# Two transformer layers: stick-breaking then top-k sparse attention, each with MLP

A Trainium2 kernel in raw Bass, and a series of changes to it. Each change is traced through the code, then its result is given.

The SP queue streams weight pieces of 1024 columns into a four-slot ring, raw. For each piece the scalar engine copies raw into w_hi in float32r, the vector engine writes the remainder into w_lo, and PE consumes the piece; `raw_full`, `hi_ready`, `lo_ready` and `piece_used` count these steps. The residual xres stays in SBUF, and each norm is built from a gained hi/lo copy in xg, squares in conv, group sums in gates and a PE average that feeds a square root and a reciprocal. Layer 0 runs eight head pairs of twelve pieces each, with the scalar engine, the vector engine and PE placing their attention steps at fixed slots e. Output projections and the MLP loops follow the same slot scheme, and layer 1 adds an indexer with top-k selection before its attention.

## The inputs

The reference program's inputs, by name, type and shape:

~~~text
x: float32 [1, 256, 2048]
attn_norm_g: float32 [2, 2048]
ffn_norm_g: float32 [2, 2048]
sb_w_qkv: float32 [1, 2048, 6144]
sb_w_o: float32 [1, 2048, 2048]
dsa_w_in: float32 [1, 2048, 5264]
dsa_q_norm_g: float32 [1, 128]
dsa_k_norm_g: float32 [1, 128]
dsa_ik_norm_g: float32 [1, 128]
dsa_w_o: float32 [1, 2048, 2048]
ffn_w_up: float32 [2, 2048, 11264]
ffn_conv_w: float32 [2, 3, 11264]
ffn_conv_b: float32 [2, 11264]
ffn_w_down: float32 [2, 5632, 2048]
~~~

## The kernel

This version passes the check below. Parts that the changes do not touch are left out, as marked.

~~~python
from contextlib import ExitStack
import numpy as np
import concourse.bass as bass
from concourse import mybir
F32 = mybir.dt.float32
F32R = mybir.dt.float32r
ALU = mybir.AluOpType
ACT = mybir.ActivationFunctionType
AX = mybir.AxisListType
P = 128
D = 2048
T = 256
KT = D // P
FF = 5632
FT = FF // P
NH = 16
PAIRS = NH // 2
KVH = 4
TOPK = min(256, T // 4)
TOPK_STEPS = 2 * (2 + 2 * (TOPK // 8) - 1 + 8)
EPS = 1e-6
ATT_SCALE = float(P) ** -0.5
WI_SCALE = float(P) ** -0.5 * float(NH) ** -0.5
BIG = 1e30
PIECE = 1024
RING = 4
QKV0 = PAIRS * 12
WO = 4 * 8
UPG = FF // 512
UP = UPG * 16
DN = 4 * (FT // 2)
# ... lines 32 to 38 left out
BASE_WO = (QKV0, L1_Q + 4 * PAIRS)
NPIECES = BASE_WO[1] + WO + UP + DN
GROUPS = 4 + 2 * UPG + 4
V_GAIN = 0
V_CONV = 4 * KT
V_DSA = V_CONV + 2 * UPG * 32
NV = V_DSA + 3
C_TRI, C_ONE, C_AVG, C_ID, C_SBM, C_CM, C_COS, C_SIN = 0, 128, 256, 384, 512, 640, 1024, 1280
NC = 1536
def build(nc, x_in, w_all, vecs_in, consts_in, out):
    with ExitStack() as ctx:
        def sb(name, shape, dt=F32, to=ctx):
            return to.enter_context(nc.sbuf_tensor(name, shape, dt))
        def sem(name):
            return ctx.enter_context(nc.semaphore(name))
        psum = ctx.enter_context(nc.psum_tensor("psum", [P, 8, 512], F32))
        raw = sb("raw", [P, RING, PIECE])
        w_hi = sb("w_hi", [P, RING, PIECE], F32R)
        w_lo = sb("w_lo", [P, RING, PIECE], F32R)
        xres = sb("xres", [P, KT, T])
        xg = sb("xg", [P, KT, 2 * T], F32R)
        vecs = sb("vecs", [P, NV + 1])
        avg_d = sb("avg_d", [P, P])
        rs = sb("rs", [P, T + 2])
        part = sb("part", [P, 4, T])
# ... lines 64 to 69 left out
        att = sb("att", [P, NH, 2 * T], F32R, att_ctx)
        cst = sb("cst", [P, NC], F32, att_ctx)
        idr = sb("idr", [P, P], F32R, att_ctx)
        with ExitStack() as l0:
# ... lines 74 to 115 left out
        rope_c = sb("rope_c", [P, 3, T], F32, l1)
        rope_s = sb("rope_s", [P, 3, T], F32, l1)
        wi_t = sb("wi_t", [P, T], F32, l1)
        wi_s = sb("wi_s", [P, 2, NH], F32, l1)
        rcs = sb("rcs", [P, 2], F32, l1)
        raw_full = [sem(f"raw_full{s}") for s in range(RING)]
        hi_ready, lo_ready, piece_used = sem("hi_ready"), sem("lo_ready"), sem("piece_used")
        gains_in, vecs_in_s, avg_in, cst_in = sem("gains_loaded"), sem("vecs_loaded"), sem("avg_loaded"), sem("cst_loaded")
        x_loaded = [sem(f"x_loaded{g}") for g in range(4)]
        stored, pads_zero, ones_set, cst_again = sem("stored"), sem("pads_zero"), sem("ones_set"), sem("cst_again")
        acc_free, b_copied = sem("acc_free"), sem("b_copied")
        x_ready, sq_ready, sqsum_ready = sem("x_ready"), sem("sq_ready"), sem("sqsum_ready")
        xhi_ready, xg_ready = sem("xhi_ready"), sem("xg_ready")
        stat_ready, root_ready, rs_ready = sem("stat_ready"), sem("root_ready"), sem("rs_ready")
        rsq_ready, id_ready = sem("rsq_ready"), sem("id_ready")
        ub_copied, up_scaled, tap0, tap1, tap2 = sem("ub_copied"), sem("up_scaled"), sem("tap0"), sem("tap1"), sem("tap2")
        silu_ready, gated, h_hi, h_ready = sem("silu_ready"), sem("gated"), sem("h_hi"), sem("h_ready")
        qb_copied, kb_copied, q_sum, k_sum = sem("qb_copied"), sem("kb_copied"), sem("q_sum"), sem("k_sum")
        q_scaled, k_scaled, q_hi, k_hi = sem("q_scaled"), sem("k_scaled"), sem("q_hi"), sem("k_hi")
        q_ready, k_ready, v_hi, v_ready = sem("q_ready"), sem("k_ready"), sem("v_hi"), sem("v_ready")
        sp_sum, sp_hi, aw_exp, aw_hi = sem("sp_sum"), sem("sp_hi"), sem("aw_exp"), sem("aw_hi")
        z_ready, az_ready, e_ready, l_ready, sp_ready = (sem(n) for n in ("z_ready", "az_ready", "e_ready", "l_ready", "sp_ready"))
        la_ready, a_ready, o_ready = sem("la_ready"), sem("a_ready"), sem("o_ready")
        att_hi, att_ready = sem("att_hi"), sem("att_ready")
        v1_ready, vcur_ready = sem("v1_ready"), sem("vcur_ready")
        tables_ready = sem("tables_ready")
        wi_copied, wi_sum, wi_turned, rcs_s, wis_ready = (sem(n) for n in ("wi_copied", "wi_sum", "wi_turned", "rcs_s", "wis_ready"))
        rb_copied, rb_sum, rb_u, rb_sq = sem("rb_copied"), sem("rb_sum"), sem("rb_u"), sem("rb_sq")
        ms_ready, ln_ready, rsn_ready = sem("ms_ready"), sem("ln_ready"), sem("rsn_ready")
        terms, roped, qr_ready = sem("terms"), sem("roped"), sem("qr_ready")
        lg_ready, rl_ready, sc_half, sc_ready = sem("lg_ready"), sem("rl_ready"), sem("sc_half"), sem("sc_ready")
        topk_s = sem("topk_step")
        s_ready, mx_ready, nm_ready, p_ready, rc_ready, pn_ready = (sem(n) for n in ("s_ready", "mx_ready", "nm_ready", "p_ready", "rc_ready", "pn_ready"))
        tr_ready, pt_ready, av_ready = sem("tr_ready"), sem("pt_ready"), sem("av_ready")
        wg = w_all.rearrange("n p k -> p n k")
        tri, neg_one = cst[:, C_TRI:C_TRI + P], cst[:, C_ONE:C_ONE + P]
        avg_h, ident = cst[:, C_AVG:C_AVG + P], cst[:, C_ID:C_ID + P]
        cmask = cst[:, C_CM:C_CM + 384]
        cos_t, sin_t = cst[:, C_COS:C_COS + T], cst[:, C_SIN:C_SIN + T]
        THREE = ((0, 0), (0, 1), (1, 0))
        at, width = (0, 128), (128, 256)
        def f32(ap):
            return ap.bitcast(F32)
        def gain(m, tile):
            return vecs[:, bass.ds(V_GAIN + m * KT + tile, 1)]
        def times(i, n):
            return 0 if i is None else i * n
        block = ctx.enter_context(nc.Block())
        @block.sync
        def _(sp_q):
            for n in range(RING):
                sp_q.dma_start(raw[:, n, :], wg[:, n, :]).then_inc(raw_full[n], 16)
            loops = (NPIECES - RING) // RING
            with sp_q.Fori(0, loops) as i:
                for s in range(RING):
                    sp_q.wait_ge(lo_ready, i * RING + s + 1)
                    sp_q.dma_start(raw[:, s, :], wg[:, bass.ds(i * RING + RING + s, 1), :]).then_inc(raw_full[s], 16)
            for n in range(RING * (loops + 1), NPIECES):
                sp_q.wait_ge(lo_ready, n - RING + 1)
                sp_q.dma_start(raw[:, n % RING, :], wg[:, n, :]).then_inc(raw_full[n % RING], 16)
        @block.gpsimd
        def _(pool):
            for g in range(1, 4):
                pool.dma_start(xres[:, 4 * g:4 * g + 4, :], x_in[:, 4 * g:4 * g + 4, :]).then_inc(x_loaded[g], 16)
            pool.dma_start(avg_d[:, :], consts_in[:, NC:NC + P]).then_inc(avg_in, 16)
            pool.dma_start(cst[:, :], consts_in[:, 0:NC]).then_inc(cst_in, 16)
            pool.dma_start(vecs[:, V_CONV:], vecs_in[:, V_CONV:]).then_inc(vecs_in_s, 16)
            pool.memset(upad[:, :, 0:2], 0.0).then_inc(pads_zero, 1)
            for g in range(4):
                pool.wait_ge(x_ready, 12 + g + 1)
                pool.dma_start(out[:, 4 * g:4 * g + 4, :], xres[:, 4 * g:4 * g + 4, :]).then_inc(stored, 16)
            pool.wait_ge(stored, 64)
        @block.scalar
        def _(act):
            def split(c, i=None, per=0):
                if c >= NPIECES:
                    return
                act.wait_ge(raw_full[c % RING], times(i, 16 * per // RING) + 16 * (c // RING + 1))
                if c >= RING or i is not None:
                    act.wait_ge(piece_used, times(i, per) + c - RING + 1)
                act.copy(w_hi[:, c % RING, :], raw[:, c % RING, :]).then_inc(hi_ready, 1)
            def norm(m, g):
                n = 4 * m + g
                if m == 0:
                    split(g)
                    act.wait_ge(x_loaded[g], 16)
                else:
                    act.wait_ge(x_ready, n - 4 + 1)
                for k in range(4):
                    act.activation(xg[:, 4 * g + k, 0:T], xres[:, 4 * g + k, :], ACT.Copy, scale=gain(m, 4 * g + k)).then_inc(xhi_ready, 1)
                if not (m == 0 and g == 0):
                    act.wait_ge(sqsum_ready, n)
                act.activation(conv[:, :, :], xres[:, 4 * g:4 * g + 4, :], ACT.Square).then_inc(sq_ready, 1)
            def root(m, bank):
                act.wait_ge(stat_ready, m + 1)
                act.activation(rs[:, :], psum[:, bank, 0:T + 2], ACT.Sqrt, bias=eps_ap).then_inc(root_ready, 1)
            def copy_b(group, bank0, last_piece):
                act.wait_ge(piece_used, last_piece + 1)
                if group:
                    act.wait_ge(x_ready, group)
                act.copy(part[:, :, :], psum[:, bank0:bank0 + 4, T:2 * T]).then_inc(b_copied, 1)
            def out_groups(base, per, m, e0=0, tail=None, head=None):
                for g in range(4):
                    for e in range(e0 if g == 0 else 0, per):
                        if head and g == 0:
                            head(e)
                        split(base + g * per + e + RING)
                        if tail and g == 0:
                            tail(e)
                        if g and e == 0 and m < 4:
                            norm(m, g - 1)
                    copy_b(4 * (m - 1) + g, 4 * (g % 2), base + g * per + per - 1)
            eps_ap = vecs[:, NV:NV + 1]
            act.dma_start(vecs[:, 0:V_CONV], vecs_in[:, 0:V_CONV]).then_inc(gains_in, 16)
            act.dma_start(xres[:, 0:4, :], x_in[:, 0:4, :]).then_inc(x_loaded[0], 16)
            act.preload_act_table_set("natural_log_exp_and_others")
            for g in range(4):
                if g == 0:
                    act.wait_ge(gains_in, 16)
                norm(0, g)
            def l0_ab(j):
                act.wait_ge(la_ready, j + 1)
                if not isinstance(j, int) or j > 0:
                    act.wait_ge(a_ready, j)
                act.activation(aw[:, :, :], psum[:, 5:7, 0:384], ACT.Exp).then_inc(aw_exp, 1)
                act.wait_ge(aw_exp, j + 1)
                if not isinstance(j, int) or j > 0:
                    act.wait_ge(o_ready, j)
                act.copy(aw_hl[:, :, 0, :], aw[:, :, :]).then_inc(aw_hi, 1)
            def l0_out(j):
                act.wait_ge(o_ready, j + 1)
                act.copy(att[:, bass.ds(2 * j, 2), 0:T], psum[:, 7, :].rearrange("p (h t) -> p h t", h=2)).then_inc(att_hi, 1)
            def l0_pair(j, i, per, first):
                for e in range(12):
                    n0 = 12 * j
                    if e != 7:
                        split((0 if i is not None else n0) + e + RING, i, per)
                    if e == 1 and not first:
                        l0_ab(j - 1)
                    if e == 2 and first:
                        act.wait_ge(vecs_in_s, 16)
                        root(0, 7)
                        act.preload_act_table_set("natural_log_exp_and_others")
                    if e == 3 and not first:
                        l0_out(j - 1)
                    if e == 3:
                        act.wait_ge(piece_used, n0 + 4)
                        if not first:
                            act.wait_ge(q_ready, j)
                        act.copy(tq[:, :, :], psum[:, 0:2, T:2 * T]).then_inc(qb_copied, 1)
                    if e == 7:
                        act.wait_ge(piece_used, n0 + 8)
                        if not first:
                            act.wait_ge(k_ready, j)
                        act.copy(tk[:, :, :], psum[:, 2:4, T:2 * T]).then_inc(kb_copied, 1)
                        split((0 if i is not None else n0) + e + RING, i, per)
                    for at_e, scaled, src, dst, done in ((4, q_scaled, q0, q_hl, q_hi), (8, k_scaled, k0, k_hl, k_hi)):
                        if e == at_e:
                            act.wait_ge(scaled, j + 1)
                            if not first:
                                act.wait_ge(z_ready, j)
                            act.copy(dst[:, :, 0, :], src[:, :, :]).then_inc(done, 1)
                    if e == 9:
                        act.wait_ge(z_ready, j + 1)
                        if not first:
                            act.wait_ge(sp_sum, j)
                        act.activation(az[:, :, :], psum[:, 5:7, 0:384], ACT.Abs).then_inc(az_ready, 1)
                        act.wait_ge(az_ready, j + 1)
                        act.activation(az[:, :, :], az[:, :, :], ACT.Exp, scale=-1.0).then_inc(e_ready, 1)
                        act.wait_ge(e_ready, j + 1)
                        act.activation(az[:, :, :], az[:, :, :], ACT.Ln, bias=1.0).then_inc(l_ready, 1)
                    if e == 11:
                        act.wait_ge(sp_sum, j + 1)
                        if not first:
                            act.wait_ge(la_ready, j)
                        act.copy(sp_hl[:, :, 0, :], sp[:, :, :]).then_inc(sp_hi, 1)
                        act.wait_ge(piece_used, n0 + 12)
                        if not first:
                            act.wait_ge(o_ready, j)
                        act.wait_ge(rs_ready, 1)
                        for st in range(2):
                            last = act.activation(v_hl[:, st, 0, :], psum[:, 4, st * T:(st + 1) * T], ACT.Copy, scale=rs[:, T + st:T + st + 1])
                        last.then_inc(v_hi, 1)
            act.wait_ge(cst_in, 16)
            act.copy(idr[:, :], ident)
            act.copy(tri_r[:, :], tri)
            act.copy(neg_r[:, :], neg_one)
            act.copy(sbm_r[:, :], cst[:, C_SBM:C_SBM + P]).then_inc(id_ready, 1)
            l0_pair(0, None, 0, True)
            with act.Fori(1, PAIRS) as i:
                l0_pair(i, i, 12, False)
            def l0_tail(e):
                if e == 1:
                    l0_ab(PAIRS - 1)
                if e == 3:
                    l0_out(PAIRS - 1)
            out_groups(BASE_WO[0], 8, 1, 0, l0_tail)
            def conv_scalars(layer, i, val, k, j):
                return vecs[:, bass.ds(V_CONV + layer * UPG * 32 + times(i, 32) + val * 16 + k * 4 + j, 1)]
            def up_slot(layer, i, e, base):
                val = int(e >= 15)
                u = 2 * UPG * layer + 2 * i + val
                f = UPG * layer + i
                if e in (7, 15):
                    act.wait_ge(piece_used, base + 16 * i + e + 1)
                    act.copy(part[:, :, :], psum[:, 4 * val:4 * val + 4, T:2 * T]).then_inc(ub_copied, 1)
                if e in (8, 16):
                    act.wait_ge(up_scaled, u + 1)
                    for k in range(4):
                        last = act.activation(conv[:, k, :], upad[:, k, 0:T], ACT.Identity,
                                              scale=conv_scalars(layer, i, val, k, 0), bias=conv_scalars(layer, i, val, k, 3))
                    last.then_inc(tap0, 1)
                if e == 10:
                    act.wait_ge(tap2, u + 1)
                    act.activation(gates[:, :, :], conv[:, :, :], ACT.Silu).then_inc(silu_ready, 1)
                if e == 19:
                    act.wait_ge(gated, f + 1)
                    act.copy(hid[:, bass.ds(4 * i, 4), 0:T], gates[:, :, :]).then_inc(h_hi, 1)
            def mlp_layer(layer):
                base = BASE_WO[layer] + WO
                m = 1 + 2 * layer
                for e in range(7):
                    split(base + e + RING)
                    if e == 0:
                        norm(m, 3)
                    if e == 4:
                        root(m, 4)
                        act.preload_act_table_set("silu_and_others")
                with act.Fori(0, UPG) as i:
                    for e in range(7, 23):
                        split(base + e + RING, i, 16)
                        up_slot(layer, i, e, base)
                out_groups(base + UP, FT // 2, 2 + 2 * layer, 7)
            mlp_layer(0)
            act.dma_start(cst[:, :], consts_in[:, 0:NC]).then_inc(cst_again, 16)
            def evac(B, bank0, nh, last_piece, nb):
                act.wait_ge(piece_used, last_piece + 1)
                if not (isinstance(B, int) and B == 0):
                    act.wait_ge(qr_ready, B)
                act.copy(tu[:, 0:nh, :], psum[:, bank0:bank0 + nh, T:2 * T]).then_inc(rb_copied, 1)
                if nb is not None:
                    act.wait_ge(rb_u, nb + 1)
                    act.activation(usq[:, 0:nh, :], tu[:, 0:nh, :], ACT.Square).then_inc(rb_sq, 1)
            def norm_scale(nh, nb):
# ... lines 360 to 363 left out
            def relu(t):
                act.wait_ge(lg_ready, t + 1)
                act.wait_ge(sc_ready, t + 1)
                act.activation(rl[:, :, :], psum[:, 6:8, 0:384], ACT.Relu).then_inc(rl_ready, 1)
# ... lines 368 to 375 left out
            def prt_copy(t):
                act.wait_ge(tr_ready, t + 1)
                act.copy(prt[:, :, :], psum[:, 6:8, 0:384]).then_inc(pt_ready, 1)
            def out_hi(t):
                act.wait_ge(av_ready, t + 1)
                act.copy(att[:, bass.ds(2 * t, 2), 0:T], psum[:, 4, :].rearrange("p (h t) -> p h t", h=2)).then_inc(att_hi, 1)
            def set_v(g):
                act.copy(v_cur[:, :, :], v_all[:, :, bass.ds(g * P, P)]).then_inc(vcur_ready, 1)
            for e in range(4):
                split(L1_QI0 + e + RING)
                if e == 0:
                    norm(2, 3)
                    act.wait_ge(cst_again, 16)
                    act.copy(idr[:, :], ident).then_inc(id_ready, 1)
            evac(0, 0, 2, L1_QI0 + 3, None)
            for e in range(4):
                split(L1_KI + e + RING)
                if e == 0:
                    root(2, 4)
                    act.preload_act_table_set("natural_log_exp_and_others")
                if e == 1:
                    evac(1, 2, 1, L1_KI + 1, 0)
            act.wait_ge(piece_used, L1_KI + 4)
            act.copy(wi_t[:, :], psum[:, 3, T:2 * T]).then_inc(wi_copied, 1)
            def block1(B, i, per, par, nb, prev_norm, t_relu, t_soft, t_av, base, v_g=None):
                for e in range(4):
# ... lines 402 to 405 left out
                    if e == 0 and t_relu is not None:
                        relu(t_relu)
                    split(base + e + RING, i, per)
                    if e == 1 and prev_norm is not None:
                        norm_scale(prev_norm[1], prev_norm[0])
# ... lines 411 to 420 left out
            for e in range(8):
                if e % 4 == 0:
                    relu(6 + e // 4)
                split(L1_V + e + RING)
            act.wait_ge(piece_used, L1_V + 8)
            for st in range(2):
# ... lines 427 to 453 left out
        @block.vector
        def _(dve):
            def split(c, i=None, per=0):
                if c >= NPIECES:
                    return
                dve.wait_ge(hi_ready, times(i, per) + c + 1)
                dve.tensor_tensor(w_lo[:, c % RING, :], raw[:, c % RING, :], f32(w_hi[:, c % RING, :]), ALU.subtract).then_inc(lo_ready, 1)
            def norm(m, g):
                n = 4 * m + g
                if m == 0:
                    split(g)
                for k in range(4):
                    dve.wait_ge(xhi_ready, 4 * n + k + 1)
                    last = dve.scalar_tensor_tensor(out=xg[:, 4 * g + k, T:2 * T], in0=xres[:, 4 * g + k, :], scalar=gain(m, 4 * g + k),
                                                    in1=f32(xg[:, 4 * g + k, 0:T]), op0=ALU.mult, op1=ALU.subtract)
                last.then_inc(xg_ready, 1)
                dve.wait_ge(sq_ready, n + 1)
                dve.tensor_reduce(gates[:, g, :], conv[:, :, :].rearrange("p k t -> p t k"), AX.X, ALU.add).then_inc(sqsum_ready, 1)
            def recip(m):
                dve.wait_ge(root_ready, m + 1)
                dve.reciprocal(rs[:, :], rs[:, :]).then_inc(rs_ready, 1)
            def add_group(o, g, bank0):
                dve.wait_ge(b_copied, o + 1)
                dve.tensor_tensor(part[:, :, :], psum[:, bank0:bank0 + 4, 0:T], part[:, :, :], ALU.add).then_inc(acc_free, 1)
                dve.wait_ge(acc_free, GROUPS * (o // 8) + (4 + 2 * UPG) * (o // 4 % 2) + g + 1)
                dve.tensor_tensor(xres[:, 4 * g:4 * g + 4, :], xres[:, 4 * g:4 * g + 4, :], part[:, :, :], ALU.add).then_inc(x_ready, 1)
            def out_groups(base, per, m, e0=0, tail=None, head=None):
                for g in range(4):
                    for e in range(e0 if g == 0 else 0, per):
                        if head and g == 0:
                            head(e)
                        split(base + g * per + e + RING)
                        if tail and g == 0:
                            tail(e)
                        if g and e == 1 and m < 4:
                            norm(m, g - 1)
                    add_group(4 * (m - 1) + g, g, 4 * (g % 2))
            dve.wait_ge(gains_in, 16)
            for g in range(4):
                norm(0, g)
            def l0_out(j):
                dve.wait_ge(att_hi, j + 1)
                dst = att[:, bass.ds(2 * j, 2), :]
                dve.tensor_tensor(dst[:, :, T:2 * T], psum[:, 7, :].rearrange("p (h t) -> p h t", h=2), f32(dst[:, :, 0:T]),
                                  ALU.subtract).then_inc(att_ready, 1)
            def l0_aw_lo(j):
                dve.wait_ge(aw_hi, j + 1)
                dve.tensor_tensor(aw_hl[:, :, 1, :], aw[:, :, :], f32(aw_hl[:, :, 0, :]), ALU.subtract).then_inc(a_ready, 1)
            def over_heads(ap, n=2):
                return ap.unsqueeze(1).to_broadcast([P, n, T])
            def l0_pair(j, i, per, first):
                n0 = None if i is not None else 12 * j
                for e in range(12):
                    if e != 7:
                        split((0 if i is not None else 12 * j) + e + RING, i, per)
                    if e == 2 and first:
                        recip(0)
                        dve.wait_ge(rs_ready, 1)
                        dve.tensor_scalar(rsq[:, :], rs[:, 0:T], ATT_SCALE, None, ALU.mult).then_inc(rsq_ready, 1)
                        dve.wait_ge(rsq_ready, 1)
                    if e == 1 and not first:
                        l0_aw_lo(j - 1)
                    if e == 3 and not first:
                        l0_out(j - 1)
                    for at_e, b_done, tmp, summed, scale, dst, done, bank in (
                            (3, qb_copied, tq, q_sum, rsq[:, :], q0, q_scaled, 0), (7, kb_copied, tk, k_sum, rs[:, 0:T], k0, k_scaled, 2)):
                        if e == at_e:
                            dve.wait_ge(b_done, j + 1)
                            dve.tensor_tensor(tmp[:, :, :], psum[:, bank:bank + 2, 0:T], tmp[:, :, :], ALU.add).then_inc(summed, 1)
                            dve.wait_ge(summed, j + 1)
                            dve.tensor_tensor(dst[:, :, :], tmp[:, :, :], over_heads(scale), ALU.mult).then_inc(done, 1)
                    if e == 7:
                        split((0 if i is not None else 12 * j) + e + RING, i, per)
                    for at_e, hi, src, dst, done in ((5, q_hi, q0, q_hl, q_ready), (8, k_hi, k0, k_hl, k_ready)):
                        if e == at_e:
                            dve.wait_ge(hi, j + 1)
                            dve.tensor_tensor(dst[:, :, 1, :], src[:, :, :], f32(dst[:, :, 0, :]), ALU.subtract).then_inc(done, 1)
                    if e == 10:
                        dve.wait_ge(l_ready, j + 1)
                        dve.scalar_tensor_tensor(out=sp[:, :, :], in0=psum[:, 5:7, 0:384], scalar=0.0, in1=az[:, :, :],
                                                 op0=ALU.max, op1=ALU.add).then_inc(sp_sum, 1)
                    if e == 11:
                        dve.wait_ge(sp_hi, j + 1)
                        dve.tensor_tensor(sp_hl[:, :, 1, :], sp[:, :, :], f32(sp_hl[:, :, 0, :]), ALU.subtract).then_inc(sp_ready, 1)
                        dve.wait_ge(v_hi, j + 1)
                        for st in range(2):
                            last = dve.scalar_tensor_tensor(out=v_hl[:, st, 1, :], in0=psum[:, 4, st * T:(st + 1) * T], scalar=rs[:, T + st:T + st + 1],
                                                            in1=f32(v_hl[:, st, 0, :]), op0=ALU.mult, op1=ALU.subtract)
                        last.then_inc(v_ready, 1)
# ... lines 543 to 545 left out
            def l0_tail(e):
                if e == 1:
                    l0_aw_lo(PAIRS - 1)
                if e == 3:
                    l0_out(PAIRS - 1)
            out_groups(BASE_WO[0], 8, 1, 0, l0_tail)
            def conv_scalars(layer, i, val, k, j):
                return vecs[:, bass.ds(V_CONV + layer * UPG * 32 + times(i, 32) + val * 16 + k * 4 + j, 1)]
            def up_slot(layer, i, e):
                val = int(e >= 15)
                u = 2 * UPG * layer + 2 * i + val
                f = UPG * layer + i
                if e in (7, 15):
                    dve.wait_ge(ub_copied, u + 1)
                    dve.tensor_tensor(part[:, :, :], psum[:, 4 * val:4 * val + 4, 0:T], part[:, :, :], ALU.add).then_inc(acc_free, 1)
                    dve.wait_ge(acc_free, GROUPS * layer + 4 + 2 * i + val + 1)
                    dve.tensor_tensor(upad[:, :, 2:T + 2], part[:, :, :], over_heads(rs[:, 0:T], 4), ALU.mult).then_inc(up_scaled, 1)
                if e in (9, 17):
                    dve.wait_ge(tap0, u + 1)
                    for j, done in ((1, tap1), (2, tap2)):
                        for k in range(4):
                            last = dve.scalar_tensor_tensor(out=conv[:, k, :], in0=upad[:, k, j:j + T], scalar=conv_scalars(layer, i, val, k, j),
                                                            in1=conv[:, k, :], op0=ALU.mult, op1=ALU.add)
                        last.then_inc(done, 1)
                        dve.wait_ge(done, u + 1)
                if e == 18:
                    dve.wait_ge(silu_ready, f + 1)
                    dve.tensor_tensor(gates[:, :, :], gates[:, :, :], conv[:, :, :], ALU.mult).then_inc(gated, 1)
                if e == 20:
                    dve.wait_ge(h_hi, f + 1)
                    dst = hid[:, bass.ds(4 * i, 4), :]
                    dve.tensor_tensor(dst[:, :, T:2 * T], gates[:, :, :], f32(dst[:, :, 0:T]), ALU.subtract).then_inc(h_ready, 1)
            def mlp_layer(layer):
                base = BASE_WO[layer] + WO
                m = 1 + 2 * layer
                if layer == 0:
                    dve.wait_ge(pads_zero, 1)
                    dve.wait_ge(vecs_in_s, 16)
                for e in range(7):
                    if e == 1:
                        norm(m, 3)
                    split(base + e + RING)
                    if e == 4:
                        recip(m)
                        dve.wait_ge(rs_ready, m + 1)
                with dve.Fori(0, UPG) as i:
                    for e in range(7, 23):
                        split(base + e + RING, i, 16)
                        up_slot(layer, i, e)
                out_groups(base + UP, FT // 2, 2 + 2 * layer, 7)
            mlp_layer(0)
            def evac(B, bank0, nh, nb):
                dve.wait_ge(rb_copied, B + 1)
                dve.tensor_tensor(tu[:, 0:nh, :], psum[:, bank0:bank0 + nh, 0:T], tu[:, 0:nh, :], ALU.add).then_inc(rb_sum, 1)
                if nb is not None:
                    dve.wait_ge(rb_sum, B + 1)
                    dve.tensor_tensor(tu[:, 0:nh, :], tu[:, 0:nh, :], over_heads(rs[:, 0:T], nh), ALU.mult).then_inc(rb_u, 1)
            def rope(B, nh, nb, c_t, s_t, dst, after=None, parts=(0, 1)):
                if 0 in parts:
                    if nb is None:
                        dve.wait_ge(rb_sum, B + 1)
                    else:
                        dve.wait_ge(rb_u, nb + 1)
                    dve.tensor_tensor(ra[:, 0:nh, :], tu[:, 0:nh, :], over_heads(c_t, nh), ALU.mult)
# ... lines 610 to 616 left out
                if 1 in parts:
                    if after is not None:
                        dve.wait_ge(*after)
                    if nb is None:
                        dve.tensor_tensor(dst, ra[:, 0:nh, :], rb[:, 0:nh, :], ALU.add).then_inc(qr_ready, 1)
                    else:
                        dve.wait_ge(roped, nb + 1)
                        dve.wait_ge(rsn_ready, nb + 1)
                        dve.tensor_tensor(dst, ra[:, 0:nh, :], rsn[:, 0:nh, :], ALU.mult).then_inc(qr_ready, 1)
            def rope_prev(B, kind, nb=None, parts=(0, 1)):
                if kind == "ki":
                    rope(B, 1, nb, rope_c[:, 2, :], rope_s[:, 2, :], ki[:, :].unsqueeze(1))
                elif kind == "qi":
                    first = isinstance(B, int) and B == 0
                    rope(B, 2, None, cos_t, sin_t, qr[:, :, :], None if first else (lg_ready, B - 1))
                elif kind == "k":
                    rope(B, 2, nb, rope_c[:, 1, :], rope_s[:, 1, :], k_all[:, 2 * (B - 9):2 * (B - 9) + 2, :])
                else:
                    after = (lg_ready, 8) if isinstance(B, int) and B == 11 else (s_ready, B - 11)
                    rope(B, 2, nb, rope_c[:, 0, :], rope_s[:, 0, :], qr[:, :, :], after, parts)
            def add_scores(t):
                dve.wait_ge(rl_ready, t + 1)
                for h in range(2):
                    dve.wait_ge(sc_half if h else sc_ready, t + 1)
                    for th in range(2):
                        c = slice(at[th], at[th] + width[th])
                        last = dve.scalar_tensor_tensor(out=score[:, c], in0=rl[:, h, c], scalar=wi_s[:, th, bass.ds(2 * t + h, 1)],
                                                        in1=score[:, c], op0=ALU.mult, op1=ALU.add)
                    last.then_inc(sc_ready if h else sc_half, 1)
            step = [0]
            def both(op):
# ... lines 648 to 652 left out
            def mask_scores():
                dve.wait_ge(sc_ready, PAIRS + 1)
                both(lambda th, c: dve.tensor_tensor(score[:, c], score[:, c], cmask[:, c], ALU.add))
                both(lambda th, c: dve.tensor_copy(work[:, c], score[:, c]))
# ... lines 657 to 661 left out
            def select(part):
                thr = top8[:, :, 7:8]
                if part == 0:
# ... lines 665 to 667 left out
                    both(lambda th, c: dve.tensor_scalar(score[:, c], score[:, c], thr[:, th, :], None, ALU.is_equal))
                else:
                    both(lambda th, c: dve.tensor_tensor_scan(cum[:, c], ones[:, 0:width[th]], score[:, c], 0.0, ALU.mult, ALU.add))
                    both(lambda th, c: dve.scalar_tensor_tensor(out=score[:, c], in0=cum[:, c], scalar=tk_n[:, th, 1:2], in1=score[:, c],
# ... lines 672 to 700 left out
                    last = dve.tensor_scalar(wi_s[:, th, :], psum[:, 4, th * P:th * P + NH], rs[:, T + th:T + th + 1], rcs[:, th:th + 1],
                                             ALU.mult, ALU.mult)
                last.then_inc(wis_ready, 1)
                dve.wait_ge(wis_ready, 1)
            for e in range(4):
                if e == 1:
                    norm(2, 3)
                split(L1_QI0 + e + RING)
                if e == 2:
                    dve.wait_ge(cst_again, 16)
                    for n in range(3):
                        dve.tensor_scalar(rope_c[:, n, :], cos_t, vecs[:, V_DSA + n:V_DSA + n + 1], None, ALU.mult)
                        last = dve.tensor_scalar(rope_s[:, n, :], sin_t, vecs[:, V_DSA + n:V_DSA + n + 1], None, ALU.mult)
                    last.then_inc(tables_ready, 1)
                    dve.tensor_scalar(cmask2[:, :], cmask, -BIG, None, ALU.add).then_inc(tables_ready, 1)
                    dve.memset(score[:, :], 0.0).then_inc(sc_ready, 1)
                    dve.memset(ones[:, :], 1.0).then_inc(ones_set, 1)
                    dve.wait_ge(ones_set, 1)
                    dve.wait_ge(tables_ready, 2)
            evac(0, 0, 2, None)
            for e in range(4):
                split(L1_KI + e + RING)
                if e == 0:
                    recip(2)
# ... lines 725 to 731 left out
            def block1(B, i, per, par, nb, prev, t_score, t_soft, t_av, base, extra=None):
                for e in range(4):
                    if e == 0 and t_soft is not None:
                        maxes(t_soft)
                        normalise(t_soft)
                    split(base + e + RING, i, per)
                    if e == 0 and t_score is not None:
                        add_scores(t_score)
# ... lines 740 to 745 left out
                    if extra is not None:
                        extra(e)
            block1(2, None, 0, 0, None, ("ki", 0), None, None, None, L1_QI, lambda e: index_weights() if e == 2 else None)
            with dve.Fori(0, 3) as i:
                block1(3 + 2 * i, i, 8, 1, None, ("qi",), 2 * i, None, None, L1_QI + 4)
                block1(4 + 2 * i, i, 8, 0, None, ("qi",), 2 * i + 1, None, None, L1_QI + 8)
            for e in range(8):
                split(L1_V + e + RING)
                if e % 4 == 0:
                    add_scores(6 + e // 4)
# ... lines 756 to 761 left out
            def topk_a(e):
                if e == 0:
                    top_rounds(6, 8)
            def topk_b(e):
                if e == 0:
                    select(0)
            def topk_c(e):
                if e == 0:
                    select(1)
# ... lines 771 to 777 left out
            def l1_head(e):
                if e in (0, 3):
                    maxes(6 + e // 3)
                    normalise(6 + e // 3)
# ... lines 782 to 791 left out
        def _(pe):
            def mm(o, lhsT, rhs, start=False):
                return pe.matmul(o, lhsT, rhs, start=start, stop=True, skip_group_check=True)
# ... lines 795 to 817 left out
            def stat(m, bank):
                pe.wait_ge(sqsum_ready, 4 * (m + 1))
                if m == 0:
                    pe.wait_ge(avg_in, 16)
                for g in range(4):
                    mm(psum[:, bank, 0:T], avg_d[:, :], gates[:, g, :], g == 0)
                for th in range(2):
                    for g in range(4):
                        last = mm(psum[:, bank, T + th:T + th + 1], gates[:, g, th * P:(th + 1) * P], avg_d[:, 0:1])
                last.then_inc(stat_ready, 1)
            def out_groups(base, layer, per, src, n0, ready, tail=None):
                for g in range(4):
                    n = GROUPS * layer + n0 + g
                    if g >= 2 or n0:
                        pe.wait_ge(acc_free, n - 1)
                    for e in range(per):
                        if g == 0:
                            ready(e)
                        proj(base + g * per + e, None, 0, 4 * (g % 2), src, 2, 2 * e, 512, e == 0)
                        if tail and g == 0:
                            tail(e)
# ... lines 839 to 870 left out
            def l0_pair(j, i, per, first):
                c0 = 0 if i is not None else 12 * j
                for e in range(12):
                    kind, q = e // 4, e % 4
                    if first and kind == 0:
                        pe.wait_ge(xg_ready, q + 1)
                    if q == 0 and not first:
                        pe.wait_ge((q_ready, k_ready, v_ready)[kind], j)
                    if kind < 2:
                        proj(c0 + e, i, per, 2 * kind, xg, 4, 4 * q, 256, q == 0)
                    else:
                        proj_tokens(c0 + e, i, per, ((psum[:, 4, 0:T], True), (psum[:, 4, T:2 * T], False)), 4, 4 * q, 256, q == 0)
                    if e == 1 and not first:
                        l0_tri(j - 1)
                    if e == 2 and first:
                        stat(0, 7)
                    if e == 3 and not first:
                        l0_av(j - 1)
                    if e == 9:
                        if first:
                            pe.wait_ge(id_ready, 1)
                        l0_logits(j)
# ... lines 893 to 895 left out
            def l0_tail(e):
                if e == 1:
                    l0_tri(PAIRS - 1)
                if e == 3:
                    l0_av(PAIRS - 1)
            def wo0_ready(e):
                if e == 0:
                    pe.wait_ge(k_ready, PAIRS)
                pe.wait_ge(att_ready, e + 1)
# ... lines 905 to 917 left out
            def mlp_layer(layer):
                base = BASE_WO[layer] + WO
                up_body(layer, 0, None, base, 1 + 2 * layer)
                with pe.Fori(1, UPG) as i:
                    up_body(layer, i, i, base, None)
                out_groups(base + UP, layer, FT // 2, hid, 4 + 2 * UPG,
                           lambda e: pe.wait_ge(h_ready, UPG * layer + e // 2 + 1))
# ... lines 925 to 943 left out
            def scores(t, g):
                pe.wait_ge(qr_ready, t + 12)
                if isinstance(t, int) and t == 0:
                    pe.wait_ge(rl_ready, PAIRS)
                    pe.wait_ge(topk_s, TOPK_STEPS)
                else:
                    pe.wait_ge(pt_ready, t)
                for h in range(2):
# ... lines 952 to 1028 left out
            def wo1_ready(e):
                if e == 0:
                    pe.wait_ge(rb_sum, 19)
                pe.wait_ge(att_ready, PAIRS + e + 1)
            out_groups(BASE_WO[1], 1, 8, att, 0, wo1_ready, l1_tail)
            mlp_layer(1)
def _pieces(w, kts, cols):
    k, n = w.shape
    return w.reshape(k // (P * kts), kts, P, n // cols, cols).transpose(3, 0, 2, 1, 4).reshape(n // cols, k // (P * kts), P, PIECE)
# ... lines 1038 to 1054 left out
def kernel(x, attn_norm_g, ffn_norm_g, sb_w_qkv, sb_w_o, dsa_w_in, dsa_q_norm_g, dsa_k_norm_g, dsa_ik_norm_g, dsa_w_o,
# ... lines 1056 to 1066 left out
    def mlp(layer):
        up = a["up"][layer]
        both = np.concatenate([_pieces(up[:, :FF], 2, 512), _pieces(up[:, FF:], 2, 512)], axis=1)
        return flat(both, _pieces(a["dn"][layer], 2, 512))
# ... lines 1071 to 1090 left out
    aps = {n: nc.dram_tensor(n, v.shape, F32, kind="ExternalInput").ap() for n, v in ins.items()}
    out = nc.dram_tensor("out_t", (P, KT, T), F32, kind="ExternalOutput").ap()
# ... lines 1093 to 1097 left out
~~~

## The check

Each version is built for the chip and then run in the instruction-level simulator with its race detector on. The run must end, and the outputs must be finite and agree with the reference within bounds. A version can fail by a data race (a PSUM bank conflict among them), a semaphore race, a deadlock, NaN or inf, wrong values, a read of memory that it has not written, or a refusal by the build. The simulator fills memory that was never written with NaN and refuses most reads of bytes that still belong to an earlier tile.

## Change 1, to the kernel above

~~~diff
--- before.py
+++ after.py
@@ -175,11 +175,6 @@
                 sp_q.dma_start(raw[:, n % RING, :], wg[:, n, :]).then_inc(raw_full[n % RING], 16)
         @block.gpsimd
         def _(pool):
-            for g in range(1, 4):
-                pool.dma_start(xres[:, 4 * g:4 * g + 4, :], x_in[:, 4 * g:4 * g + 4, :]).then_inc(x_loaded[g], 16)
-            pool.dma_start(avg_d[:, :], consts_in[:, NC:NC + P]).then_inc(avg_in, 16)
-            pool.dma_start(cst[:, :], consts_in[:, 0:NC]).then_inc(cst_in, 16)
-            pool.dma_start(vecs[:, V_CONV:], vecs_in[:, V_CONV:]).then_inc(vecs_in_s, 16)
             pool.memset(upad[:, :, 0:2], 0.0).then_inc(pads_zero, 1)
             for g in range(4):
                 pool.wait_ge(x_ready, 12 + g + 1)
@@ -228,6 +223,11 @@
             eps_ap = vecs[:, NV:NV + 1]
             act.dma_start(vecs[:, 0:V_CONV], vecs_in[:, 0:V_CONV]).then_inc(gains_in, 16)
             act.dma_start(xres[:, 0:4, :], x_in[:, 0:4, :]).then_inc(x_loaded[0], 16)
+            for g in range(1, 4):
+                act.dma_start(xres[:, 4 * g:4 * g + 4, :], x_in[:, 4 * g:4 * g + 4, :]).then_inc(x_loaded[g], 16)
+            act.dma_start(avg_d[:, :], consts_in[:, NC:NC + P]).then_inc(avg_in, 16)
+            act.dma_start(vecs[:, V_CONV:], vecs_in[:, V_CONV:]).then_inc(vecs_in_s, 16)
+            act.dma_start(cst[:, :], consts_in[:, 0:NC]).then_inc(cst_in, 16)
             act.preload_act_table_set("natural_log_exp_and_others")
             for g in range(4):
                 if g == 0:
~~~

The change moves the start-up loads of xres groups 1 to 3, avg_d, cst and the tail of vecs from the gpsimd queue to the scalar queue, with vecs now issued before cst. Two things are to be checked: whether every reader of these buffers is still held by its own load semaphore, and whether nothing left on the gpsimd queue relied on following those loads.

`x_loaded[1]` to `x_loaded[3]`, `avg_in`, `vecs_in_s` and `cst_in` each still receive 16 from one start-up DMA over the same bytes. In the scalar engine's `norm(0, g)`, `act.wait_ge(x_loaded[g], 16)` precedes the reads of xres, and the vector engine reads those tiles only after `xhi_ready`, which the same activations raise. PE's `stat` waits for `avg_in` at 16 when m is 0. The scalar engine waits for `cst_in` at 16 before `act.copy(idr[:, :], ident)` and for `vecs_in_s` at 16 before `root(0, 7)`. The vector engine waits for `vecs_in_s` in `mlp_layer(0)`. None of these waits depends on the issuing queue, so every reader stays held.

What remains on the gpsimd queue is the memset of two upad columns in each tile, four stores and the wait on `stored`. The memset touches no loaded buffer. Store g waits for `x_ready` at 13 + g, which the vector engine raises after its last add into that group of xres. The moved DMAs carry no wait, so they are issued before the first norm and block nothing.

Verdict: it passes the check.

Result: the version passed the check.

## Change 2, to the kernel above

~~~diff
--- before.py
+++ after.py
@@ -247,9 +247,8 @@
                 act.copy(att[:, bass.ds(2 * j, 2), 0:T], psum[:, 7, :].rearrange("p (h t) -> p h t", h=2)).then_inc(att_hi, 1)
             def l0_pair(j, i, per, first):
                 for e in range(12):
+                    split((0 if i is not None else 12 * j) + e + RING, i, per)
                     n0 = 12 * j
-                    if e != 7:
-                        split((0 if i is not None else n0) + e + RING, i, per)
                     if e == 1 and not first:
                         l0_ab(j - 1)
                     if e == 2 and first:
~~~

In the scalar engine's l0_pair, the split at the top of each slot loses its e != 7 test and moves above the n0 assignment. Two things are to be checked: whether hi_ready rises exactly once for each weight piece over a pair, and whether the slot-7 wait on piece_used ahead of the tk copy can be met by PE without that copy.

At e = 7 of pair 0 the moved call runs `split(11)`, and the older call below the tk copy runs `split(11)` again. Each copies `raw[:, 3, :]` into `w_hi[:, 3, :]` behind the same two waits: `raw_full[3]` at 48 and `piece_used` at 8. Between them stand only `act.wait_ge(piece_used, n0 + 8)`, already met, and the tk copy. The scalar engine does not wait on `hi_ready` there, so nothing tells it that the first write has finished; for az the kernel does place such a wait, `act.wait_ge(az_ready, j + 1)`, between two of its own instructions. The second write of w_hi is unordered against the first.

A second fault lies in the count: 4 from `norm`, 7 from slots 0 to 6 and 2 from slot 7 make `hi_ready` 13 with only pieces 0 to 11 split. The vector engine's `split(12)` then passes early, but that belongs to slot 8.

The slot-7 wait asks for `piece_used` at 8, the very threshold the tk copy itself waits for, so PE meets it without that copy. Nothing stalls, and the double write is reached as a data race.

Verdict: it fails with a data race.

Result: the version failed with a data race.

~~~text
RaceCondition: Single-core race (core 0)
WRITE(w_hi) without proper synchronization with prior op WRITE(w_hi) which is Activation instruction #41, but this WRITE is only synchronized with Activation instructions through #36.
Prior Instruction I-198 : ACT TensorCopy wait:S[piece_used]>=8 out=[dt.float32r@w_hi_set+3072:[[4096, 128], [1, 1024]]] in=[dt.float32@raw_set+3072:[[4096, 128], [1, 1024]]]  update:S[hi_ready]++1
Current Instruction I-203 : ACT TensorCopy wait:S[piece_used]>=8 out=[dt.float32r@w_hi_set+3072:[[4096, 128], [1, 1024]]] in=[dt.float32@raw_set+3072:[[4096, 128], [1, 1024]]]  update:S[hi_ready]++1
~~~

## Change 3, on top of change 1

~~~diff
--- before.py
+++ after.py
@@ -122,7 +122,7 @@
         hi_ready, lo_ready, piece_used = sem("hi_ready"), sem("lo_ready"), sem("piece_used")
         gains_in, vecs_in_s, avg_in, cst_in = sem("gains_loaded"), sem("vecs_loaded"), sem("avg_loaded"), sem("cst_loaded")
         x_loaded = [sem(f"x_loaded{g}") for g in range(4)]
-        stored, pads_zero, ones_set, cst_again = sem("stored"), sem("pads_zero"), sem("ones_set"), sem("cst_again")
+        stored, pads_zero, ones_set = sem("stored"), sem("pads_zero"), sem("ones_set")
         acc_free, b_copied = sem("acc_free"), sem("b_copied")
         x_ready, sq_ready, sqsum_ready = sem("x_ready"), sem("sq_ready"), sem("sqsum_ready")
         xhi_ready, xg_ready = sem("xhi_ready"), sem("xg_ready")
@@ -247,13 +247,11 @@
                 act.copy(att[:, bass.ds(2 * j, 2), 0:T], psum[:, 7, :].rearrange("p (h t) -> p h t", h=2)).then_inc(att_hi, 1)
             def l0_pair(j, i, per, first):
                 for e in range(12):
+                    split((0 if i is not None else 12 * j) + e + RING, i, per)
                     n0 = 12 * j
-                    if e != 7:
-                        split((0 if i is not None else n0) + e + RING, i, per)
                     if e == 1 and not first:
                         l0_ab(j - 1)
                     if e == 2 and first:
-                        act.wait_ge(vecs_in_s, 16)
                         root(0, 7)
                         act.preload_act_table_set("natural_log_exp_and_others")
                     if e == 3 and not first:
@@ -268,7 +266,6 @@
                         if not first:
                             act.wait_ge(k_ready, j)
                         act.copy(tk[:, :, :], psum[:, 2:4, T:2 * T]).then_inc(kb_copied, 1)
-                        split((0 if i is not None else n0) + e + RING, i, per)
                     for at_e, scaled, src, dst, done in ((4, q_scaled, q0, q_hl, q_hi), (8, k_scaled, k0, k_hl, k_hi)):
                         if e == at_e:
                             act.wait_ge(scaled, j + 1)
@@ -341,13 +338,15 @@
                     if e == 4:
                         root(m, 4)
                         act.preload_act_table_set("silu_and_others")
+                if layer == 0:
+                    act.wait_ge(vecs_in_s, 16)
                 with act.Fori(0, UPG) as i:
                     for e in range(7, 23):
                         split(base + e + RING, i, 16)
                         up_slot(layer, i, e, base)
                 out_groups(base + UP, FT // 2, 2 + 2 * layer, 7)
             mlp_layer(0)
-            act.dma_start(cst[:, :], consts_in[:, 0:NC]).then_inc(cst_again, 16)
+            act.dma_start(cst[:, :], consts_in[:, 0:NC]).then_inc(cst_in, 16)
             def evac(B, bank0, nh, last_piece, nb):
                 act.wait_ge(piece_used, last_piece + 1)
                 if not (isinstance(B, int) and B == 0):
@@ -385,7 +384,7 @@
                 split(L1_QI0 + e + RING)
                 if e == 0:
                     norm(2, 3)
-                    act.wait_ge(cst_again, 16)
+                    act.wait_ge(cst_in, 32)
                     act.copy(idr[:, :], ident).then_inc(id_ready, 1)
             evac(0, 0, 2, L1_QI0 + 3, None)
             for e in range(4):
@@ -504,8 +503,7 @@
             def l0_pair(j, i, per, first):
                 n0 = None if i is not None else 12 * j
                 for e in range(12):
-                    if e != 7:
-                        split((0 if i is not None else 12 * j) + e + RING, i, per)
+                    split((0 if i is not None else 12 * j) + e + RING, i, per)
                     if e == 2 and first:
                         recip(0)
                         dve.wait_ge(rs_ready, 1)
@@ -522,8 +520,6 @@
                             dve.tensor_tensor(tmp[:, :, :], psum[:, bank:bank + 2, 0:T], tmp[:, :, :], ALU.add).then_inc(summed, 1)
                             dve.wait_ge(summed, j + 1)
                             dve.tensor_tensor(dst[:, :, :], tmp[:, :, :], over_heads(scale), ALU.mult).then_inc(done, 1)
-                    if e == 7:
-                        split((0 if i is not None else 12 * j) + e + RING, i, per)
                     for at_e, hi, src, dst, done in ((5, q_hi, q0, q_hl, q_ready), (8, k_hi, k0, k_hl, k_ready)):
                         if e == at_e:
                             dve.wait_ge(hi, j + 1)
@@ -707,7 +703,7 @@
                     norm(2, 3)
                 split(L1_QI0 + e + RING)
                 if e == 2:
-                    dve.wait_ge(cst_again, 16)
+                    dve.wait_ge(cst_in, 32)
                     for n in range(3):
                         dve.tensor_scalar(rope_c[:, n, :], cos_t, vecs[:, V_DSA + n:V_DSA + n + 1], None, ALU.mult)
                         last = dve.tensor_scalar(rope_s[:, n, :], sin_t, vecs[:, V_DSA + n:V_DSA + n + 1], None, ALU.mult)
~~~

The change issues the slot-7 split at the top of its slot on both engines, moves the scalar engine's vecs_in_s wait to mlp_layer, and folds cst_again into cst_in. Two things are to be checked: whether the eps_ap column of vecs has landed before root(0, 7) reads it, and whether waiting for cst_in at 32 guarantees that the second load of cst is complete.

V_CONV is 64 and NV is 64 + 704 + 3 = 771, so `eps_ap` is column 771, inside the load of `vecs[:, V_CONV:]`. The scalar queue issues that load directly before cst, and `act.wait_ge(cst_in, 16)` precedes `l0_pair(0, None, 0, True)`, hence `root(0, 7)`. Both loads span 128 partitions and so use all 16 DMA engines. The Trainium skill, "DMA: Bandwidth & Descriptors", states that each engine consumes its ring in order and that a semaphore increment lands only after that engine's earlier writes. All 16 increments of cst therefore imply the vecs tail has landed.

The second load of cst is issued long after the scalar engine passed `cst_in` at 16. The first load's 16 were spent by then, so the two are never in flight together, and 32 requires every increment of the second.

The slot-7 split waits for `piece_used` at n0 + 8, which the tk copy also needs, and raises `hi_ready` before that copy. Each engine now calls it once per slot, twelve per pair, so the counts agree.

Verdict: it passes the check.

Result: the version passed the check.

## Change 4, on top of change 3

~~~diff
--- before.py
+++ after.py
@@ -130,6 +130,7 @@
         rsq_ready, id_ready = sem("rsq_ready"), sem("id_ready")
         ub_copied, up_scaled, tap0, tap1, tap2 = sem("ub_copied"), sem("up_scaled"), sem("tap0"), sem("tap1"), sem("tap2")
         silu_ready, gated, h_hi, h_ready = sem("silu_ready"), sem("gated"), sem("h_hi"), sem("h_ready")
+        up_sum = sem("up_sum")
         qb_copied, kb_copied, q_sum, k_sum = sem("qb_copied"), sem("kb_copied"), sem("q_sum"), sem("k_sum")
         q_scaled, k_scaled, q_hi, k_hi = sem("q_scaled"), sem("k_scaled"), sem("q_hi"), sem("k_hi")
         q_ready, k_ready, v_hi, v_ready = sem("q_ready"), sem("k_ready"), sem("v_hi"), sem("v_ready")
@@ -252,6 +253,7 @@
                     if e == 1 and not first:
                         l0_ab(j - 1)
                     if e == 2 and first:
+                        act.wait_ge(vecs_in_s, 16)
                         root(0, 7)
                         act.preload_act_table_set("natural_log_exp_and_others")
                     if e == 3 and not first:
@@ -266,6 +268,7 @@
                         if not first:
                             act.wait_ge(k_ready, j)
                         act.copy(tk[:, :, :], psum[:, 2:4, T:2 * T]).then_inc(kb_copied, 1)
+                        split((0 if i is not None else n0) + e + RING, i, per)
                     for at_e, scaled, src, dst, done in ((4, q_scaled, q0, q_hl, q_hi), (8, k_scaled, k0, k_hl, k_hi)):
                         if e == at_e:
                             act.wait_ge(scaled, j + 1)
~~~

The change declares a semaphore up_sum, adds a vecs_in_s wait before root(0, 7), and adds a split call after the tk copy in the scalar engine's l0_pair. Two things are to be checked: whether each weight piece is split once there, so that hi_ready matches the counts the vector engine waits for, and whether vecs_in_s reaches 16 without needing work behind the new wait.

In the version it starts from, the scalar engine's `l0_pair` calls `split` at the top of all twelve slots, e = 7 included. The added line calls it once more after the tk copy with the same argument. For pair 0 that is `split(11)` twice, and both times `act.copy` writes `w_hi[:, 3, :]` after `raw_full[3]` at 48 and `piece_used` at 8. The instructions between them wait only for `piece_used` at 8, which concerns piece 7, and copy PSUM into tk. No wait there follows from completion of the first w_hi write, so the second write is unordered against it. The count breaks too: `hi_ready` stands at 13 after slot 7 instead of 12, and the vector engine's `split(12)`, which asks for 13, could read w_hi before piece 12 is copied. That read comes in slot 8, after the double write.

`vecs_in_s` is raised by a DMA that the scalar engine issues at the head of its stream, before any norm and without a wait. Nothing behind the new wait feeds it, so slot 2 goes through and execution reaches the double write in slot 7.

Verdict: it fails with a data race.

Result: the version failed with a data race.

~~~text
RaceCondition: Single-core race (core 0)
WRITE(w_hi) without proper synchronization with prior op WRITE(w_hi) which is Activation instruction #47, but this WRITE is only synchronized with Activation instructions through #42.
Prior Instruction I-198 : ACT TensorCopy wait:S[piece_used]>=8 out=[dt.float32r@w_hi_set+3072:[[4096, 128], [1, 1024]]] in=[dt.float32@raw_set+3072:[[4096, 128], [1, 1024]]]  update:S[hi_ready]++1
Current Instruction I-203 : ACT TensorCopy wait:S[piece_used]>=8 out=[dt.float32r@w_hi_set+3072:[[4096, 128], [1, 1024]]] in=[dt.float32@raw_set+3072:[[4096, 128], [1, 1024]]]  update:S[hi_ready]++1
~~~

## Change 5, on top of change 3

~~~diff
--- before.py
+++ after.py
@@ -130,6 +130,7 @@
         rsq_ready, id_ready = sem("rsq_ready"), sem("id_ready")
         ub_copied, up_scaled, tap0, tap1, tap2 = sem("ub_copied"), sem("up_scaled"), sem("tap0"), sem("tap1"), sem("tap2")
         silu_ready, gated, h_hi, h_ready = sem("silu_ready"), sem("gated"), sem("h_hi"), sem("h_ready")
+        up_sum = sem("up_sum")
         qb_copied, kb_copied, q_sum, k_sum = sem("qb_copied"), sem("kb_copied"), sem("q_sum"), sem("k_sum")
         q_scaled, k_scaled, q_hi, k_hi = sem("q_scaled"), sem("k_scaled"), sem("q_hi"), sem("k_hi")
         q_ready, k_ready, v_hi, v_ready = sem("q_ready"), sem("k_ready"), sem("v_hi"), sem("v_ready")
@@ -302,9 +303,9 @@
             with act.Fori(1, PAIRS) as i:
                 l0_pair(i, i, 12, False)
             def l0_tail(e):
-                if e == 1:
+                if e == 0:
                     l0_ab(PAIRS - 1)
-                if e == 3:
+                if e == 2:
                     l0_out(PAIRS - 1)
             out_groups(BASE_WO[0], 8, 1, 0, l0_tail)
             def conv_scalars(layer, i, val, k, j):
@@ -459,13 +460,13 @@
                 dve.tensor_tensor(w_lo[:, c % RING, :], raw[:, c % RING, :], f32(w_hi[:, c % RING, :]), ALU.subtract).then_inc(lo_ready, 1)
             def norm(m, g):
                 n = 4 * m + g
-                if m == 0:
-                    split(g)
                 for k in range(4):
                     dve.wait_ge(xhi_ready, 4 * n + k + 1)
                     last = dve.scalar_tensor_tensor(out=xg[:, 4 * g + k, T:2 * T], in0=xres[:, 4 * g + k, :], scalar=gain(m, 4 * g + k),
                                                     in1=f32(xg[:, 4 * g + k, 0:T]), op0=ALU.mult, op1=ALU.subtract)
                 last.then_inc(xg_ready, 1)
+                if m == 0:
+                    split(g)
                 dve.wait_ge(sq_ready, n + 1)
                 dve.tensor_reduce(gates[:, g, :], conv[:, :, :].rearrange("p k t -> p t k"), AX.X, ALU.add).then_inc(sqsum_ready, 1)
             def recip(m):
@@ -489,6 +490,7 @@
                     add_group(4 * (m - 1) + g, g, 4 * (g % 2))
             dve.wait_ge(gains_in, 16)
             for g in range(4):
+                dve.wait_ge(x_loaded[g], 16)
                 norm(0, g)
             def l0_out(j):
                 dve.wait_ge(att_hi, j + 1)
~~~

The change declares up_sum, calls the scalar engine's l0_tail steps one slot earlier, puts the vector engine's start-up split(g) after its xg writes, and adds x_loaded waits there. Two things are to be checked: whether PE can raise la_ready and o_ready for the last pair without splits queued behind l0_ab and l0_out, and whether norm(0, g) on both engines proceeds without a circular wait.

PE's `l0_tail` calls `l0_tri(PAIRS - 1)` after its projection at e = 1 and `l0_av(PAIRS - 1)` after e = 3, so it has consumed pieces 96 to 99 by then. Those were split in slots 8 to 11 of the last pair. Moving `l0_ab` from slot 1 to slot 0 puts one split behind it, piece 101, which PE projects at e = 5. Moving `l0_out` to slot 2 puts piece 103 behind it, projected at e = 7. The vector engine's `l0_aw_lo(7)` follows its `split(101)`, whose scalar half runs in slot 1, ahead of `l0_out`. Neither `la_ready` nor `o_ready` needs a split queued behind its wait.

In `norm(0, g)` the scalar split of piece g waits only for `raw_full[g]`, and the x loads were issued earlier without a wait. The vector engine needs `xhi_ready` up to 4g + 4, `hi_ready` at g + 1 and `sq_ready` at g + 1. Before its Square, the scalar engine needs `sqsum_ready` at g, raised by the vector engine's group g - 1. Each wait points to earlier work, so no circle forms, and `lo_ready` still counts pieces 0 to 3 in order.

Verdict: it passes the check.

Result: the version passed the check.
